# A change to a kernel

A Trainium2 kernel in raw Bass. Each change is traced through the code before it is run; then its result is given, and at the end why.

## The inputs

From the reference program:

~~~python
D_MODEL = 2048
BATCH = 1
SEQ = 256
DEPTH = 2
CHUNK = 64
RMS_EPS = 1e-6
A_HEAD_DIM = 64
A_HEADS = (D_MODEL // 2) // A_HEAD_DIM
A_KV_HEADS = A_HEADS // 4
A_Q_PER_KV = A_HEADS // A_KV_HEADS
A_WIDTH = A_HEADS * A_HEAD_DIM
A_KV_WIDTH = A_KV_HEADS * A_HEAD_DIM
WINDOW = 128
WIN_CHUNKS = WINDOW // CHUNK
BAND = WIN_CHUNKS * CHUNK
GMLP_BLOCK = 128
B_GROUP_DIM = 128
B_GROUPS = (D_MODEL // 2) // B_GROUP_DIM
B_WIDTH = B_GROUPS * B_GROUP_DIM
HYB_IN_WIDTH = A_WIDTH + 2 * A_KV_WIDTH + 2 * B_WIDTH
HYB_MIX_WIDTH = A_WIDTH + B_WIDTH
C_HEAD_DIM = 128
C_HEADS = D_MODEL // C_HEAD_DIM
C_WIDTH = C_HEADS * C_HEAD_DIM
SB_QBLOCK = 128
FFN_HIDDEN = ((8 * D_MODEL // 3 + 255) // 256) * 256
N_EVEN = (DEPTH + 1) // 2
N_ODD = DEPTH // 2
kernel_name = "hybrid_swa_gmlp_stickbreaking_encoder"
_drawn_inputs = setup_inputs
def setup_inputs(seed: int = 0) -> dict:
    key = jax.random.key(seed)
    ks = jax.random.split(key, 20)
    nrm = lambda k, shape, scale: jax.random.normal(k, shape, jnp.float32) * scale
    return {
        "x": nrm(ks[0], (BATCH, SEQ, D_MODEL), 1.0),
        "mixer_norm_w": 1.0 + nrm(ks[1], (DEPTH, D_MODEL), 0.02),
        "ffn_norm_w": 1.0 + nrm(ks[2], (DEPTH, D_MODEL), 0.02),
        "w_ffn_gate": nrm(ks[3], (DEPTH, D_MODEL, FFN_HIDDEN), D_MODEL ** -0.5),
        "w_ffn_up": nrm(ks[4], (DEPTH, D_MODEL, FFN_HIDDEN), D_MODEL ** -0.5),
        "w_ffn_down": nrm(ks[5], (DEPTH, FFN_HIDDEN, D_MODEL), FFN_HIDDEN ** -0.5),
        "hyb_w_in": nrm(ks[6], (N_EVEN, D_MODEL, HYB_IN_WIDTH), D_MODEL ** -0.5),
        "hyb_q_norm_w": 1.0 + nrm(ks[7], (N_EVEN, A_HEAD_DIM), 0.02),
        "hyb_k_norm_w": 1.0 + nrm(ks[8], (N_EVEN, A_HEAD_DIM), 0.02),
        "hyb_sinks": nrm(ks[9], (N_EVEN, A_HEADS), 0.5),
        "hyb_gate_norm_w": 1.0 + nrm(ks[10], (N_EVEN, B_GROUPS, B_GROUP_DIM), 0.02),
        "hyb_w_spatial": nrm(ks[11], (N_EVEN, B_GROUPS, GMLP_BLOCK, GMLP_BLOCK), GMLP_BLOCK ** -0.5),
        "hyb_b_spatial": 1.0 + nrm(ks[12], (N_EVEN, B_GROUPS, GMLP_BLOCK), 0.02),
        "hyb_w_out": nrm(ks[13], (N_EVEN, HYB_MIX_WIDTH, D_MODEL), HYB_MIX_WIDTH ** -0.5),
        "sb_w_qkv": nrm(ks[14], (N_ODD, D_MODEL, 3 * C_WIDTH), D_MODEL ** -0.5),
        "sb_w_out": nrm(ks[15], (N_ODD, C_WIDTH, D_MODEL), C_WIDTH ** -0.5),
    }
def setup_inputs(seed=0):
    import zlib
    import numpy as np
    out = dict(_drawn_inputs(seed))
    spreads = {}
    factors = {'mixer_norm_w': 2.754,
     'ffn_norm_w': 3.141,
     'hyb_q_norm_w': 8.0,
     'hyb_k_norm_w': 8.0,
     'hyb_sinks': 7.168,
     'hyb_gate_norm_w': 7.041,
     'hyb_b_spatial': 6.128}
    for name, (base, spread) in spreads.items():
        noise = np.random.default_rng([zlib.crc32(name.encode()), seed]).standard_normal(out[name].shape)
        drawn = base * np.exp(spread * noise) if base else spread * noise
        out[name] = __import__('jax').numpy.asarray(drawn.astype(out[name].dtype))
    for name, factor in factors.items():
        out[name] = (out[name] * factor).astype(out[name].dtype)
    return out
~~~

## The kernel

This version passes the check below. Parts that the changes do not touch are left out, as marked.

~~~python
from contextlib import ExitStack
import numpy as np
import concourse.bass as bass
import concourse.mybir as mybir
from concourse.alu_op_type import AluOpType as ALU
F32 = mybir.dt.float32
F32R = mybir.dt.float32r
ACTF = mybir.ActivationFunctionType
AX = mybir.AxisListType
P = 128
SEQ = 256
D = 2048
TT = SEQ // P
KT = D // P
CH = 512
FFN = 5632
FK = FFN // P
EPS = 1e-6
A_DIM, A_HEADS, A_KV = 64, 16, 4
A_PER = A_HEADS // A_KV
A_W, A_KVW = A_HEADS * A_DIM, A_KV * A_DIM
CHUNK = 64
B_GROUPS, B_DIM = 8, 128
B_W = B_GROUPS * B_DIM
C_DIM, C_HEADS = 128, 16
GRP = CH // P
IN_W = A_W + 2 * A_KVW + 2 * B_W
FULL = [4] * (KT // 4)
DOWN = [4] * 5 + [2, 2] + [4] * 5
PHASES = [
    ("in", 1, 7, FULL), ("out", 4, 1, FULL), ("up", FFN // CH, 2, FULL), ("down", D // CH, 1, DOWN),
    ("qkv", 4, 3, FULL), ("out", 4, 1, FULL), ("up", FFN // CH, 2, FULL), ("down", D // CH, 1, DOWN),
]
RING = 4
XT_PIECES = [0, 2, 4, 6, 8, 12, 16]
WARM_UP = 14
PIECE_AT = {0: 0, 1: 1, 2: 2, 3: 3, 4: 4, 6: 5}
class Phase:
    def __init__(self, n, unit0, chunk0, turn0):
        self.name, self.count, self.chunks, self.unit_tiles = PHASES[n]
        self.layer = 0 if n < 4 else 1
        self.units = self.chunks * len(self.unit_tiles)
        self.slots = 2 * self.units
        self.per_chunk = 2 * len(self.unit_tiles)
        self.unit0, self.half0, self.chunk0, self.turn0 = unit0, 2 * unit0, chunk0, turn0
        self.turns = {"in": 23, "out": 1, "up": 1, "down": 1 if n < 7 else 0, "qkv": 4}[self.name]
    def half(self, i, s):
        return self.half0 + i * self.slots + s
    def chunk(self, i, c):
        return self.chunk0 + i * self.chunks + c
    def last_half(self, i, c):
        return self.half(i, (c + 1) * self.per_chunk - 1)
    def turn(self, i, k=0):
        return self.turn0 + i * self.turns + k
    def tiles(self, s):
        q = s % self.per_chunk
        n = self.unit_tiles[q // 2] // 2
        return sum(self.unit_tiles[: q // 2]) + (q % 2) * n, n
def make_phases():
    out, unit0, chunk0, turn0 = [], 0, 0, 0
    for n in range(len(PHASES)):
        ph = Phase(n, unit0, chunk0, turn0)
        out.append(ph)
        unit0 += ph.count * ph.units
        if ph.name not in ("out", "down"):
            chunk0 += ph.count * ph.chunks
        turn0 += ph.count * ph.turns
    return out
PH = make_phases()
BLOCKS = 2 * A_KV
BLOCK0 = 22
IN_END = PH[0].slots
def block_start(n):
    return BLOCK0 + 4 * n
IN_TURNS = sorted(
    [(15, "k"), (21, "q0"), (29, "q1"), (45, "gate0"), (50, "mix0"), (IN_END + 1, "gate1"), (IN_END + 4, "mix1")]
    + [(block_start(n) + 5, f"p{n}") for n in range(BLOCKS)]
    + [(block_start(n) + 6, f"o{n}") for n in range(BLOCKS)]
)
IN_TURN = {name: k for k, (_, name) in enumerate(IN_TURNS)}
ROOT = {name: n for n, name in enumerate(["x", "k", "q0", "q1", "g0", "g1", "ffn0", "mix1", "ffn1"])}
SLOPES = [float(np.float32(2.0 ** (-8.0 * (h + 1) / A_HEADS))) for h in range(A_HEADS)]
def roots_per(name):
    return {"x": TT, "k": TT * A_KV, "q0": TT * 8, "q1": TT * 8, "g0": TT * GRP, "g1": TT * GRP}.get(name, TT)
def tails(n, i, first, s, ahead):
    ph, t = PH[n], s - ahead
    out = []
    if not first:
        out.append((ph, i - 1, t + ph.slots))
    elif n:
        out.append((PH[n - 1], PH[n - 1].count - 1, t + PH[n - 1].slots))
    if t >= 0:
        out.append((ph, i, t))
    return out
LOG_EXP_SET = 6
RESIDUAL = {1: (0, 1, "ffn0"), 3: (1, 2, "mix1"), 5: (2, 3, "ffn1"), 7: (3, None, None)}
def diagonal(ap):
    return ap.rearrange("p (b k) -> p b k", b=3)[:, 0:3:2, :]
def build(nc, x, xT, normw, w_gate, w_up, w_down, w_in, qkw, sinks, gnw, ws, bs, w_out0, w_qkv, w_out1,
          ident, dist, tri, strict, out):
    es = ExitStack()
    with es:
        def sem(name):
            return es.enter_context(nc.semaphore(name))
        def sb(name, shape, dt=F32, ctx=None):
            return (ctx or es).enter_context(nc.sbuf_tensor(name, shape, dt))
        x_sb = sb("x_sb", [P, TT, D])
        xT_hi = sb("xT_hi", [P, KT, SEQ], F32R)
        xT_lo = sb("xT_lo", [P, KT, SEQ], F32R)
        raw = sb("raw", [P, RING, 4, CH])
        w_hi = sb("w_hi", [P, RING, 2, CH], F32R)
# ... lines 112 to 117 left out
        strict_sb = sb("strict_sb", [P, P])
        normw_sb = sb("normw_sb", [P, 4, KT])
        sinks_sb = sb("sinks_sb", [P, A_HEADS])
        bs_sb = sb("bs_sb", [P, B_GROUPS])
# ... lines 122 to 133 left out
        with ExitStack() as c0:
            m0_hi = sb("m0_hi", [P, KT, SEQ], F32R, c0)
            m0_lo = sb("m0_lo", [P, KT, SEQ], F32R, c0)
            kv = sb("kv", [P, TT, CH], F32, c0)
            k2 = sb("k2", [P, TT, A_KV, 2, A_DIM], F32, c0)
# ... lines 139 to 146 left out
            with ExitStack() as c1:
                xT_raw = sb("xT_raw", [P, KT, SEQ], F32, c1)
            att = sb("att", [P, 2, A_PER * SEQ], F32, c0)
            gs = sb("gs", [P, TT, CH], F32, c0)
# ... lines 151 to 156 left out
        with ExitStack() as c3:
            m1_hi = sb("m1_hi", [P, KT, SEQ], F32R, c3)
            m1_lo = sb("m1_lo", [P, KT, SEQ], F32R, c3)
            qk1 = sb("qk1", [P, TT, CH], F32, c3)
            v1 = sb("v1", [P, TT, CH], F32, c3)
# ... lines 162 to 168 left out
        acc = es.enter_context(nc.psum_tensor("acc", [P, 2, TT, CH], F32))
        turn = es.enter_context(nc.psum_tensor("turn", [P, 2 * CH], F32))
        zb = es.enter_context(nc.psum_tensor("zb", [P, 2 * CH], F32))
        xt_squares = [kv[:, :, :].rearrange("p a b -> p (a b)"), k2[:, :, :, :, :].rearrange("p a b c d -> p (a b c d)"),
                      v2[:, :, :, :, :].rearrange("p a b c d -> p (a b c d)"), kT[:, :, :].rearrange("p a b -> p (a b)")]
        xt_landed = [sem(f"xt_landed{q}") for q in range(len(XT_PIECES) - 1)]
        first_landed = [sem(f"first_landed{u}") for u in range(2)]
        nw_landed = sem("nw_landed")
# ... lines 177 to 209 left out
        SMALL = [(ident_sb[:], ident), (tri_sb[:], tri), (strict_sb[:], strict), (dist_sb[:], dist),
                 (sinks_sb[:], sinks), (bs_sb[:], bs), (qkw_sb[:, 0:2], qkw), (gnw_sb[:], gnw),
                 (wsT[0:CHUNK], ws[0:CHUNK]), (wsT[CHUNK:P, :, CHUNK:P], ws[CHUNK:P, :, CHUNK:P])]
        def f32(ap):
            return ap.bitcast(F32)
        def lhs(ph):
            if ph.name == "out":
                return (m0_hi, m0_lo) if ph.layer == 0 else (m1_hi, m1_lo)
            return (hT_hi, hT_lo) if ph.name == "down" else (xT_hi, xT_lo)
        def fresh(ph):
            return hid if ph.name == "down" else (kv, qk1)[ph.layer]
        u_col, g_col = A_W + 2 * A_KVW, A_W + 2 * A_KVW + B_W
        IN_COLS = [A_W, 0, CH, g_col, u_col, g_col + CH, u_col + CH]
        def weights(ph, i, c):
            if ph.name == "in":
                return w_in, IN_COLS[c]
            if ph.name == "out":
                return (w_out0, w_out1)[ph.layer], i * CH
            if ph.name == "up":
                return (w_gate, w_up)[c][ph.layer], i * CH
            if ph.name == "down":
                return w_down[ph.layer], i * CH
            return w_qkv, i * CH + c * C_HEADS * C_DIM
        def acc_pair(ph, c):
            return c % 2
        block = es.enter_context(nc.Block())
        @block.sync
        def _(sp):
            def load_x(piece):
                k0, k1 = XT_PIECES[piece:piece + 2]
                sp.dma_start(xT_raw[:, k0:k1, :], xT[:, k0:k1, :]).then_inc(xt_landed[piece], 16)
            for n, ph in enumerate(PH):
                def unit(i, u):
                    c, k = u // len(ph.unit_tiles), u % len(ph.unit_tiles)
                    nk, k0 = ph.unit_tiles[k], sum(ph.unit_tiles[:k])
                    w, col = weights(ph, i, c)
                    src = w.rearrange("(k p) n -> p k n", p=P)[:, k0:k0 + nk, bass.ds(col, CH)]
                    if n == 0 and u in (0, 1):
                        sp.dma_start(raw[:, u, 0:2, :], src[:, 0:2, :]).then_inc(first_landed[u], 16)
                        load_x(2 * u + 1)
# ... lines 250 to 254 left out
                for u in range(ph.units):
                    if n == 0 and u < 4:
                        load_x(u + min(u, 2))
                    unit(0, u)
# ... lines 259 to 267 left out
        def _(pool):
# ... lines 269 to 272 left out
            for dst, src in SMALL:
                pool.dma_start(dst, src).then_inc(small_landed, 16)
            last = PH[-1]
            base = 2 * D // CH * 3
            def store(i):
                pool.wait_ge(x_added, base + 2 * i + 2)
                pool.dma_start(out.rearrange("(t p) d -> p t d", p=P)[:, :, bass.ds(i * CH, CH)],
                               x_sb[:, :, bass.ds(i * CH, CH)]).then_inc(stored, 16)
# ... lines 281 to 284 left out
        def _(act):
            loaded = [None]
            def log_and_exp():
                if loaded[0] != LOG_EXP_SET:
                    act.add_instruction(mybir.InstLoadActFuncSet(name=nc.get_next_instruction_name(), ins=[], outs=[],
                                                                 engine=mybir.EngineType.Activation, act_func_set_id=LOG_EXP_SET))
                loaded[0] = LOG_EXP_SET
            def other_table():
                loaded[0] = None
            act.dma_start(normw_sb[:], normw).then_inc(nw_landed, 16)
            log_and_exp()
            def half(ph, i, s):
                if ph is PH[0] and s in PIECE_AT:
                    piece = PIECE_AT[s]
                    act.wait_ge(xt_landed[piece], 16)
                    if piece == 0:
                        act.wait_ge(nw_landed, 16)
                    for k in range(*XT_PIECES[piece:piece + 2]):
                        ins = nc.scalar.activation(xT_hi[:, k, :], xT_raw[:, k, :], ACTF.Copy, scale=normw_sb[:, 0, k:k + 1])
                    ins.then_inc(xt_hi, 1)
                u = s // 2
                _, nk = ph.tiles(s)
                if ph is PH[0] and s in (0, 2):
                    act.wait_ge(first_landed[u], 16)
                elif s % 2 == 0 or ph is PH[0] and s in (1, 3):
                    act.wait_ge(raw_landed[u % RING], 16 * (ph.unit0 // RING + i * (ph.units // RING) + u // RING + 1))
                if ph is not PH[0] or s >= RING:
                    act.wait_ge(products_done, 2 * (ph.half(i, s) - RING) + 2)
                k = (s % 2) * nk
                nc.scalar.activation(w_hi[:, s % RING, 0:nk, :], raw[:, u % RING, k:k + nk, :], ACTF.Copy).then_inc(hi_ready, 1)
            def take_hi(K, dst, src, scale=None):
                act.wait_ge(turned, K + 1)
                for n, (d, s) in enumerate(zip(dst, src)):
                    if scale is None:
                        ins = nc.scalar.activation(d, s, ACTF.Copy)
                    else:
                        ins = nc.scalar.activation(d, s, ACTF.Copy, scale=scale[n])
                ins.then_inc(act_took, 1)
            def take_root(name):
                r, n = ROOT[name], roots_per(name)
                log_and_exp()
                act.wait_ge(root_var, r + 1)
                nc.scalar.activation(log[:, 0:n], var[:, 0:n], ACTF.Ln).then_inc(root_log, 1)
                act.wait_ge(root_log, r + 1)
                nc.scalar.activation(root[:, 0:n], log[:, 0:n], ACTF.Exp, scale=-0.5).then_inc(root_y, 1)
            def residual(ph, i, t):
                before, row, name = RESIDUAL[PH.index(ph)]
                if row is None:
                    return
                if t == ph.slots:
                    for tt in range(TT):
                        act.wait_ge(x_added, 2 * (before * (D // CH) + i) + tt + 1)
                        nc.scalar.activation(zb[:, tt * CH:(tt + 1) * CH], fresh(ph)[:, tt, :], ACTF.Square,
                                             accum_out=squares[:, tt, bass.ds(i, 1)]).then_inc(squared, 1)
                if t == ph.slots + 1:
                    take_hi(ph.turn(i), [xT_hi[:, bass.ds(i * 4 + k, 1), :] for k in range(4)],
                            [turn[:, k * SEQ:(k + 1) * SEQ] for k in range(4)],
                            [normw_sb[:, row, bass.ds(i * 4 + k, 1)] for k in range(4)])
                if t == ph.slots + 2:
                    nc.scalar.activation(x_sb[:, :, bass.ds(i * CH, CH)], fresh(ph)[:, :, :], ACTF.Copy).then_inc(kept, 1)
                    if isinstance(i, int) and i == ph.count - 1:
                        take_root(name)
            def in_work(t):
                ph = PH[0]
                if 3 <= t <= 6:
                    nc.scalar.activation(xt_squares[t - 3], xT_raw[:, 4 * t - 12:4 * t - 8, :].rearrange("p k t -> p (k t)"),
# ... lines 351 to 381 left out
                for b in range(2):
# ... lines 383 to 396 left out
                    if t == (45, 58)[b]:
                        K = ph.turn(0, IN_TURN[f"gate{b}"])
# ... lines 399 to 406 left out
                for n in range(BLOCKS):
                    s, g, T = block_start(n), n // 2, n % 2
                    W = P * (T + 1)
                    if t == s + 2:
                        log_and_exp()
                        act.wait_ge(top_ready, n + 1)
                        for j in range(A_PER):
                            a = att[:, n % 2, j * W:(j + 1) * W]
                            nc.scalar.activation(a, a, ACTF.Exp, bias=neg_top[:, j:j + 1], accum_out=sums[:, j:j + 1])
                        nc.scalar.activation(sink_e[:, :], sink_e[:, :], ACTF.Exp).then_inc(exp_done, 1)
                    if t == s + 5:
                        w = CH if T else CH // 2
                        take_hi(ph.turn(0, IN_TURN[f"p{n}"]), [pT[:, 0, 0:w]], [turn[:, 0:w]])
                    if t == s + 6:
                        o4 = turn[:, 0:CH].rearrange("p (k o t) -> p k o t", k=2, o=2)
                        take_hi(ph.turn(0, IN_TURN[f"o{n}"]),
                                [m0_hi[o * 64:o * 64 + 64, 2 * g:2 * g + 2, T * P:(T + 1) * P] for o in range(2)],
                                [o4[o * 64:o * 64 + 64, :, o, :] for o in range(2)])
            def up_work(ph, i, t):
                if t == 9:
                    act.wait_ge(acc_read, 2 * ph.chunk(i, 0) + 2)
                    nc.scalar.activation(hid[:, :, :], hid[:, :, :], ACTF.Silu).then_inc(silu_done, 1)
                    other_table()
                if t == ph.slots + 1:
                    take_hi(ph.turn(i), [hT_hi[:, bass.ds(4 * i, 4), :]], [turn[:, :].rearrange("p (k t) -> p k t", k=4)])
            def qkv_work(ph, g, t):
                if t == 9:
                    take_hi(ph.turn(g, 0), [qT1[:, 0:2, :].rearrange("p h t -> p (h t)")], [turn[:, 0:CH]])
                if t == 17:
                    take_hi(ph.turn(g, 1), [kT1[:, 0:2, :].rearrange("p h t -> p (h t)")], [turn[:, 0:CH]])
                zv = zb[:, :].rearrange("p (h c) -> p h c", h=2)[:, :, 0:3 * P]
                for p in range(2):
                    n = 2 * g + p
                    if t == 18 + p:
                        act.wait_ge(z_done, n + 1)
                        nc.scalar.activation(zs[:, p], zv, ACTF.Copy).then_inc(z_copied, 1)
                    if t == 19 + 2 * p:
                        act.wait_ge(z_copied, n + 1)
                        nc.scalar.activation(work[:, p], zs[:, p], ACTF.Abs).then_inc(z_abs, 1)
                    if t == 20 + p:
                        act.wait_ge(z_abs, n + 1)
                        nc.scalar.activation(work[:, p], work[:, p], ACTF.Exp, scale=-1.0).then_inc(z_exp, 1)
                    if t == 20 + 3 * p:
                        act.wait_ge(z_exp, n + 1)
                        nc.scalar.activation(work[:, p], work[:, p], ACTF.Ln, bias=1.0).then_inc(z_log, 1)
                    if t == 22 + 3 * p:
                        act.wait_ge(soft_ready, n + 1)
                        nc.scalar.activation(soft_hi[:, p], soft[:, p], ACTF.Copy).then_inc(soft_rounded, 1)
                    if t == 24 + 3 * p:
                        act.wait_ge(diff_ready, n + 1)
                        nc.scalar.activation(work[:, p], work[:, p], ACTF.Exp).then_inc(w_exp, 1)
                    if t == 26 + 3 * p:
                        take_hi(ph.turn(g, 2 + p), [m1_hi[:, bass.ds(4 * g + 2 * p, 2), :]],
                                [turn[:, 0:CH].rearrange("p (h t) -> p h t", h=2)])
            def between(ph, i, t):
                if ph.name == "in":
                    in_work(t)
                elif ph.name == "up":
                    up_work(ph, i, t)
                elif ph.name == "qkv":
                    qkv_work(ph, i, t)
                else:
                    residual(ph, i, t)
            for n, ph in enumerate(PH):
                def iteration(i, first):
                    for s in range(ph.slots):
                        half(ph, i, s)
                        if n == 0 and s == 16:
                            act.dma_start(x_sb[:], x.rearrange("(t p) d -> p t d", p=P)).then_inc(x_landed, 16)
                        for work_of in tails(n, i, first, s, 2):
                            between(*work_of)
                iteration(0, True)
                if ph.count > 1:
                    with act.Fori(1, ph.count) as i:
                        iteration(i, False)
        @block.vector
        def _(dve):
            links = [0]
            def link(ins):
                links[0] += 1
                ins.then_inc(dve_chain, 1)
                dve.wait_ge(dve_chain, links[0])
            def half(ph, i, s):
                if ph is PH[0] and s in PIECE_AT:
                    piece = PIECE_AT[s]
                    dve.wait_ge(xt_hi, piece + 1)
                    for k in range(*XT_PIECES[piece:piece + 2]):
                        ins = nc.vector.scalar_tensor_tensor(out=xT_lo[:, k, :], in0=xT_raw[:, k, :], scalar=normw_sb[:, 0, k:k + 1],
                                                             in1=f32(xT_hi[:, k, :]), op0=ALU.mult, op1=ALU.subtract)
                    ins.then_inc(xt_lo, 1)
                _, nk = ph.tiles(s)
                k = (s % 2) * nk
                dve.wait_ge(hi_ready, ph.half(i, s) + 1)
                nc.vector.tensor_tensor(w_lo[:, s % RING, 0:nk, :], raw[:, (s // 2) % RING, k:k + nk, :],
                                        f32(w_hi[:, s % RING, 0:nk, :]), ALU.subtract).then_inc(lo_ready, 1)
            def evacuate(ph, i, c, dst, const=None):
                for tt in range(TT):
                    dve.wait_ge(products_done, 2 * ph.last_half(i, c) + tt + 1)
                    if const is None:
                        ins = nc.vector.tensor_scalar(dst[:, tt, :], acc[:, acc_pair(ph, c), tt, :], rstd[:, tt:tt + 1], None, ALU.mult)
                    else:
                        ins = nc.vector.tensor_scalar(dst[:, tt, :], acc[:, acc_pair(ph, c), tt, :], rstd[:, tt:tt + 1], const,
                                                      ALU.mult, ALU.mult)
                    ins.then_inc(acc_read, 1)
            def give_var(name, sums_in, width):
                n = roots_per(name)
                if sums_in is not None:
                    shape = sums_in.shape
                    dst = var[:, 0:n]
                    if len(shape) == 4:
                        dst = dst.rearrange("p (t h) -> p t h", t=shape[1])
                    link(nc.vector.tensor_reduce(dst, sums_in, AX.X, ALU.add))
                nc.vector.tensor_scalar(var[:, 0:n], var[:, 0:n], 1.0 / width, EPS, ALU.mult, ALU.add).then_inc(root_var, 1)
            def refine(name, dst=None):
                n = roots_per(name)
                y, v, w = root[:, 0:n], var[:, 0:n], step[:, 0:n]
                dve.wait_ge(root_y, ROOT[name] + 1)
                link(nc.vector.tensor_tensor(w, v, y, ALU.mult))
                link(nc.vector.tensor_tensor(w, w, y, ALU.mult))
                link(nc.vector.tensor_scalar(w, w, -0.5, 1.5, ALU.mult, ALU.add))
                link(nc.vector.tensor_tensor(y if dst is None else dst, y, w, ALU.mult))
            def take_lo(K, dst, src, hi, scale=None):
                dve.wait_ge(act_took, K + 1)
                for n, (d, s, h) in enumerate(zip(dst, src, hi)):
                    if scale is None:
                        ins = nc.vector.tensor_tensor(d, s, f32(h), ALU.subtract)
                    else:
                        ins = nc.vector.scalar_tensor_tensor(out=d, in0=s, scalar=scale[n], in1=f32(h), op0=ALU.mult, op1=ALU.subtract)
                ins.then_inc(dve_took, 1)
            def take(K, dst, src, scale=None):
                dve.wait_ge(turned, K + 1)
                if scale is None:
                    nc.vector.tensor_copy(dst, src).then_inc(dve_took, 1)
                else:
                    nc.vector.tensor_scalar(dst, src, scale, None, ALU.mult).then_inc(dve_took, 1)
            def leave(ph, i, c):
                if ph.name == "in":
                    if c == 1:
                        dve.wait_ge(v_ready, 1)
                    evacuate(ph, i, c, [kv, qs, qs, gs, us, gs, us][c])
                elif ph.name == "qkv":
                    if c == 0:
                        evacuate(ph, i, c, qk1, C_DIM ** -0.5)
                    else:
                        evacuate(ph, i, c, (qk1, v1)[c - 1])
                elif ph.name == "up":
                    if c == 0:
                        evacuate(ph, i, c, hid)
                        return
                    dve.wait_ge(silu_done, ph.layer * ph.count + i + 1)
                    for tt in range(TT):
                        dve.wait_ge(products_done, 2 * ph.last_half(i, 1) + tt + 1)
                        nc.vector.scalar_tensor_tensor(out=hid[:, tt, :], in0=acc[:, 1, tt, :], scalar=rstd[:, tt:tt + 1],
                                                       in1=hid[:, tt, :], op0=ALU.mult, op1=ALU.mult).then_inc(acc_read, 1)
                else:
                    before, row, _ = RESIDUAL[PH.index(ph)]
                    dve.wait_ge(kept, 1 + (D // CH) * before + (0 if row is None else i))
                    for tt in range(TT):
                        dve.wait_ge(products_done, 2 * ph.last_half(i, 0) + tt + 1)
                        xs = x_sb[:, tt, bass.ds(i * CH, CH)]
                        dst = xs if row is None else fresh(ph)[:, tt, :]
                        nc.vector.tensor_tensor(dst, acc[:, 0, tt, :], xs, ALU.add).then_inc(x_added, 1)
            def residual(ph, i, t):
                before, row, name = RESIDUAL[PH.index(ph)]
                if row is None:
                    return
                if t == ph.slots + 1:
                    take_lo(ph.turn(i), [xT_lo[:, bass.ds(i * 4 + k, 1), :] for k in range(4)],
                            [turn[:, k * SEQ:(k + 1) * SEQ] for k in range(4)],
                            [xT_hi[:, bass.ds(i * 4 + k, 1), :] for k in range(4)],
                            [normw_sb[:, row, bass.ds(i * 4 + k, 1)] for k in range(4)])
                if isinstance(i, int) and i == ph.count - 1:
                    if t == ph.slots + 2:
                        dve.wait_ge(squared, 2 * (before + 1) * (D // CH))
                        give_var(name, squares[:, :, :], D)
                    if t == ph.slots + 3:
                        refine(name, rstd[:, :])
            def in_work(t):
                ph = PH[0]
                if 5 <= t <= 7:
                    dve.wait_ge(xt_squared, t - 3)
# ... lines 588 to 659 left out
                for n in range(BLOCKS):
                    s, g, T = block_start(n), n // 2, n % 2
                    W = P * (T + 1)
# ... lines 663 to 665 left out
                        for j in range(A_PER):
                            at = (j % 2) * CH + (j // 2) * W
                            ins = nc.vector.scalar_tensor_tensor(out=a[:, j, :], in0=dist_sb[:, T * P:T * P + W],
                                                                 scalar=SLOPES[A_PER * g + j], in1=zb[:, at:at + W],
                                                                 op0=ALU.mult, op1=ALU.add)
                        ins.then_inc(logits_read, 1)
                    if t == s + 1:
                        sk = sinks_sb[:, A_PER * g:A_PER * (g + 1)]
                        dve.wait_ge(logits_read, n + 1)
                        link(nc.vector.tensor_reduce(top[:, :], a, AX.X, ALU.max))
                        link(nc.vector.tensor_tensor(top[:, :], top[:, :], sk, ALU.max))
                        nc.vector.tensor_tensor(sink_e[:, :], sk, top[:, :], ALU.subtract)
                        nc.vector.tensor_scalar(neg_top[:, :], top[:, :], -1.0, None, ALU.mult).then_inc(top_ready, 1)
                    if t == s + 3:
                        dve.wait_ge(exp_done, n + 1)
                        link(nc.vector.tensor_tensor(sums[:, :], sums[:, :], sink_e[:, :], ALU.add))
                        link(nc.vector.reciprocal(inv[:, :], sums[:, :]))
                        nc.vector.tensor_tensor(a, a, inv[:, :].unsqueeze(2).to_broadcast([P, A_PER, W]), ALU.mult).then_inc(p_ready, 1)
                    if t == s + 5:
                        if T:
                            take(ph.turn(0, IN_TURN[f"p{n}"]), pT[:, 1, :], turn[:, CH:2 * CH])
                        else:
                            take(ph.turn(0, IN_TURN[f"p{n}"]), pT[:, 0, CH // 2:CH], turn[:, CH:CH + CH // 2])
                    if t == s + 6:
                        o4 = turn[:, 0:CH].rearrange("p (k o t) -> p k o t", k=2, o=2)
                        at = [(slice(o * 64, o * 64 + 64), slice(2 * g, 2 * g + 2), slice(T * P, (T + 1) * P)) for o in range(2)]
                        take_lo(ph.turn(0, IN_TURN[f"o{n}"]), [m0_lo[w] for w in at],
                                [o4[o * 64:o * 64 + 64, :, o, :] for o in range(2)], [m0_hi[w] for w in at])
            def up_work(ph, i, t):
                if t == 17:
                    hv = hT_hi[:, bass.ds(4 * i, 4), :]
                    take_lo(ph.turn(i), [hT_lo[:, bass.ds(4 * i, 4), :]], [turn[:, :].rearrange("p (k t) -> p k t", k=4)], [hv])
            def qkv_work(ph, g, t):
                if t == 9:
                    take(ph.turn(g, 0), qT1[:, 2:4, :].rearrange("p h t -> p (h t)"), turn[:, CH:2 * CH])
                if t == 17:
                    take(ph.turn(g, 1), kT1[:, 2:4, :].rearrange("p h t -> p (h t)"), turn[:, CH:2 * CH])
                zv = zb[:, :].rearrange("p (h c) -> p h c", h=2)[:, :, 0:3 * P]
                for p in range(2):
                    n = 2 * g + p
                    if t == 21 + 3 * p:
                        dve.wait_ge(z_log, n + 1)
                        nc.vector.scalar_tensor_tensor(out=soft[:, p], in0=zs[:, p], scalar=0.0, in1=work[:, p],
                                                       op0=ALU.max, op1=ALU.add).then_inc(soft_made, 1)
                        dve.wait_ge(soft_made, n + 1)
                        for h in range(2):
                            d = diagonal(soft[:, p, h])
                            ins = nc.vector.tensor_tensor(d, d, strict_sb[:, :].unsqueeze(1).to_broadcast([P, 2, P]), ALU.mult)
                        ins.then_inc(soft_ready, 1)
                    if t == 22 + 3 * p:
                        dve.wait_ge(soft_rounded, n + 1)
                        nc.vector.tensor_tensor(soft_lo[:, p], soft[:, p], f32(soft_hi[:, p]), ALU.subtract).then_inc(soft_split, 1)
                    if t == 23 + 3 * p:
                        dve.wait_ge(sum_done, n + 1)
                        nc.vector.tensor_tensor(work[:, p], zs[:, p], zv, ALU.subtract).then_inc(diff_ready, 1)
                    if t == 25 + 3 * p:
                        dve.wait_ge(w_exp, n + 1)
                        for h in range(2):
                            d = diagonal(work[:, p, h])
                            ins = nc.vector.scalar_tensor_tensor(out=d, in0=d, scalar=1.0,
                                                                 in1=strict_sb[:, :].unsqueeze(1).to_broadcast([P, 2, P]),
                                                                 op0=ALU.min, op1=ALU.mult)
                        ins.then_inc(w_ready, 1)
                    if t == 26 + 3 * p:
                        at = (slice(None), bass.ds(4 * g + 2 * p, 2), slice(None))
                        take_lo(ph.turn(g, 2 + p), [m1_lo[at]], [turn[:, 0:CH].rearrange("p (h t) -> p h t", h=2)], [m1_hi[at]])
            def between(ph, i, t):
                if ph.name == "in":
                    in_work(t)
                elif ph.name == "up":
                    up_work(ph, i, t)
                elif ph.name == "qkv":
                    qkv_work(ph, i, t)
                else:
                    residual(ph, i, t)
            for n, ph in enumerate(PH):
                def iteration(i, first):
                    for s in range(ph.slots):
                        for w, j, t in tails(n, i, first, s, 2):
                            if w is PH[0] and t == 11:
                                leave(w, j, 0)
                            elif t and t % w.per_chunk == 0 and t <= w.slots and not (w is PH[0] and t == 8):
                                leave(w, j, t // w.per_chunk - 1)
                        half(ph, i, s)
                        for work_of in tails(n, i, first, s, 2):
                            between(*work_of)
                iteration(0, True)
                if ph.count > 1:
                    with dve.Fori(1, ph.count) as i:
                        iteration(i, False)
            leave(PH[-1], PH[-1].count - 1, 0)
        @block.tensor
        def _(pe):
            def stationary_ready(n, s):
                ph = PH[n]
                if n == 0:
                    if s in PIECE_AT:
                        pe.wait_ge(xt_lo, PIECE_AT[s] + 1)
                    return
                prev = PH[n - 1]
                k0, nk = ph.tiles(s)
                if n == 1:
                    K = prev.turn(0, IN_TURN[f"o{2 * s + 1}" if s < 4 else f"mix{(s - 4) // 2}"])
                elif n == 5:
                    K = prev.turn(s // 2, 2 + s % 2)
                else:
                    K = prev.turn((k0 + nk - 1) // 4)
                pe.wait_ge(dve_took, K + 1)
            def accumulator_free(n, i, c, tt, first):
                ph = PH[n]
                if ph.name == "in":
                    if c >= 2:
                        pe.wait_ge(acc_read, 2 * ph.chunk(0, c - 2) + tt + 1)
                elif ph.name in ("out", "down"):
                    if first:
                        i0, c0 = {1: (0, 6), 3: (PH[2].count - 1, 0), 5: (PH[4].count - 1, 2), 7: (PH[6].count - 1, 0)}[n]
                        pe.wait_ge(acc_read, 2 * PH[n - 1].chunk(i0, c0) + tt + 1)
                    else:
                        pe.wait_ge(x_added, 2 * (RESIDUAL[n][0] * (D // CH) + i - 1) + tt + 1)
                elif first and c == 0:
                    pe.wait_ge(x_added, 2 * ((RESIDUAL[n - 1][0] + 1) * (D // CH) - 1) + tt + 1)
                elif c == 2:
                    pe.wait_ge(acc_read, 2 * ph.chunk(i, 0) + tt + 1)
                elif not first:
                    pe.wait_ge(acc_read, 2 * ph.chunk(i - 1, 2 if ph.chunks == 3 and c == 0 else c) + tt + 1)
            def half(n, i, s, first):
                ph = PH[n]
                c, q = s // ph.per_chunk, s % ph.per_chunk
                k0, nk = ph.tiles(s)
                hi, lo = lhs(ph)
                if first and c == 0:
                    stationary_ready(n, s)
                pe.wait_ge(lo_ready, ph.half(i, s) + 1)
                for tt in range(TT):
                    if q == 0:
                        accumulator_free(n, i, c, tt, first)
                    dst = acc[:, acc_pair(ph, c), tt, :]
                    for k in range(nk):
                        h, l = hi[:, k0 + k, tt * P:(tt + 1) * P], lo[:, k0 + k, tt * P:(tt + 1) * P]
                        wh, wl = w_hi[:, s % RING, k, :], w_lo[:, s % RING, k, :]
                        nc.tensor.matmul(dst, h, wh, start=q == 0 and k == 0, stop=False)
                        nc.tensor.matmul(dst, h, wl, start=False, stop=False)
                        ins = nc.tensor.matmul(dst, l, wh, start=False, stop=q == ph.per_chunk - 1 and k == nk - 1)
                    ins.then_inc(products_done, 1)
            def turn_free(K):
                if isinstance(K, int) and K == 0:
                    return
                pe.wait_ge(act_took, K)
                pe.wait_ge(dve_took, K)
            def turn_tiles(K, tiles):
                turn_free(K)
                for at, src in tiles:
                    ins = nc.tensor.transpose(turn[:, at:at + P], src, ident_sb[:, :])
                ins.then_inc(turned, 1)
            def turn_chunk(K, src):
                turn_tiles(K, [(k * SEQ + tt * P, src[:, tt, k * P:(k + 1) * P]) for k in range(4) for tt in range(TT)])
            def residual(ph, i, t):
                before, row, _ = RESIDUAL[PH.index(ph)]
                if row is not None and t == ph.slots + 1:
                    pe.wait_ge(x_added, 2 * (before * (D // CH) + i) + 2)
                    turn_chunk(ph.turn(i), fresh(ph))
            def in_work(t):
                ph = PH[0]
                if t == 9:
                    pe.wait_ge(xt_summed, 3)
# ... lines 831 to 857 left out
                for n in range(BLOCKS):
                    s, g, T = block_start(n), n // 2, n % 2
                    W = P * (T + 1)
                    if t == s:
                        K = ph.turn(0, IN_TURN["q0" if g < 2 else "q1"]) + 1
# ... lines 863 to 869 left out
                                                   kT[o:o + 64, g, 0:W], start=True, stop=True)
                        ins.then_inc(logits_done, 1)
                    if t == s + 5:
                        pe.wait_ge(p_ready, n + 1)
                        a = att[:, n % 2, :]
                        if T:
                            tiles = [(k * CH + j * P, a[:, j * W + k * P:j * W + (k + 1) * P]) for k in range(2) for j in range(A_PER)]
                        else:
                            tiles = [((j // 2) * CH + (j % 2) * P, a[:, j * W:(j + 1) * W]) for j in range(A_PER)]
                        turn_tiles(ph.turn(0, IN_TURN[f"p{n}"]), tiles)
                    if t == s + 6:
                        pe.wait_ge(v_ready, 1)
                        turn_free(ph.turn(0, IN_TURN[f"o{n}"]))
                        for k in range(T + 1):
                            ins = nc.tensor.matmul(turn[:, 0:CH], v2[:, k, g].rearrange("p o d -> p (o d)"), pT[:, k, :],
                                                   start=k == 0, stop=k == T)
                        ins.then_inc(turned, 1)
            def up_work(ph, i, t):
                if t == ph.slots + 1:
                    pe.wait_ge(acc_read, 2 * ph.chunk(i, 1) + 2)
                    turn_chunk(ph.turn(i), hid)
            def qkv_work(ph, g, t):
                if t in (9, 17):
                    c = (t - 9) // 8
                    pe.wait_ge(acc_read, 2 * ph.chunk(g, c) + 2)
                    turn_chunk(ph.turn(g, c), qk1)
                for p in range(2):
                    n = 2 * g + p
                    if t == 18 + p:
                        pe.wait_ge(act_took, ph.turn(g, 1) + 1)
                        pe.wait_ge(dve_took, ph.turn(g, 1) + 1)
                        if p:
                            pe.wait_ge(z_copied, n)
                        elif not (isinstance(g, int) and g == 0):
                            pe.wait_ge(diff_ready, n)
                        for h in range(2):
                            kh, qh = kT1[:, 2 * p + h, :], qT1[:, 2 * p + h, :]
                            nc.tensor.matmul(zb[:, h * CH:h * CH + SEQ], kh[:, 0:P], qh[:, :], start=True, stop=True)
                            ins = nc.tensor.matmul(zb[:, h * CH + SEQ:h * CH + SEQ + P], kh[:, P:], qh[:, P:], start=True, stop=True)
                        ins.then_inc(z_done, 1)
                    if t == 23 + 3 * p:
                        if isinstance(g, int) and g == 0:
                            pe.wait_ge(masks_rounded, 1)
                        pe.wait_ge(soft_split, n + 1)
                        if p:
                            pe.wait_ge(diff_ready, n)
                        else:
                            pe.wait_ge(z_copied, n + 2)
                        for h in range(2):
                            z = zb[:, h * CH:h * CH + 3 * P]
                            nc.tensor.matmul(z, tri_r[:, :], soft_hi[:, p, h, :], start=True, stop=False)
                            nc.tensor.matmul(z, tri_r[:, :], soft_lo[:, p, h, :], start=False, stop=False)
                            nc.tensor.matmul(z[:, P:2 * P], ones_r[:, :], soft_hi[:, p, h, 2 * P:], start=False, stop=False)
                            ins = nc.tensor.matmul(z[:, P:2 * P], ones_r[:, :], soft_lo[:, p, h, 2 * P:], start=False, stop=True)
                        ins.then_inc(sum_done, 1)
                    if t == 26 + 3 * p:
                        pe.wait_ge(w_ready, n + 1)
                        pe.wait_ge(acc_read, 2 * ph.chunk(g, 2) + 2)
                        turn_free(ph.turn(g, 2 + p))
                        for h in range(2):
                            col = (2 * p + h) * C_DIM
                            o = turn[:, h * SEQ:(h + 1) * SEQ]
                            nc.tensor.matmul(o, v1[:, 0, col:col + C_DIM], work[:, p, h, 0:2 * P], start=True, stop=False)
                            ins = nc.tensor.matmul(o[:, P:], v1[:, 1, col:col + C_DIM], work[:, p, h, 2 * P:], start=False, stop=True)
                        ins.then_inc(turned, 1)
            def between(ph, i, t):
                if ph.name == "in":
                    in_work(t)
                elif ph.name == "up":
                    up_work(ph, i, t)
                elif ph.name == "qkv":
                    qkv_work(ph, i, t)
                else:
                    residual(ph, i, t)
            pe.wait_ge(cleared, 1)
            for _ in range(WARM_UP):
                nc.tensor.matmul(turn[:, 0:P], ones_sb[:, :], ones_sb[:, :], start=True, stop=True)
            for n, ph in enumerate(PH):
                def iteration(i, first):
                    for s in range(ph.slots):
                        for work_of in tails(n, i, first, s, 0):
                            between(*work_of)
                        half(n, i, s, first)
                iteration(0, True)
                if ph.count > 1:
                    with pe.Fori(1, ph.count) as i:
                        iteration(i, False)
def shape_constants():
    r = np.arange(P)
    dist = np.zeros((P, 3 * P), np.float32)
    for tile, cols in ((0, slice(0, P)), (1, slice(P, 3 * P))):
        q = tile * P + r[:, None]
        k = np.arange(P * (tile + 1))[None, :]
        band = (k // CHUNK <= q // CHUNK) & (k // CHUNK > q // CHUNK - 128 // CHUNK)
        dist[:, cols] = np.where(band, -np.abs(q - k), -1e30)
    return {
# ... lines 966 to 970 left out
def kernel(x, mixer_norm_w, ffn_norm_w, w_ffn_gate, w_ffn_up, w_ffn_down, hyb_w_in, hyb_q_norm_w, hyb_k_norm_w,
# ... lines 972 to 974 left out
    def lay(a):
        return np.ascontiguousarray(np.asarray(a))
    def feature_major(w):
        return np.asarray(w).reshape(KT, P).T
    x2 = np.asarray(x)[0]
    qw, kw = np.asarray(hyb_q_norm_w)[0], np.asarray(hyb_k_norm_w)[0]
    arrays = {
        "x": lay(x2),
        "xT": lay(x2.T.reshape(KT, P, SEQ).transpose(1, 0, 2)),
        "normw": lay(np.stack([feature_major(w[layer]) for layer in range(2) for w in (mixer_norm_w, ffn_norm_w)], axis=1)),
        "w_gate": lay(w_ffn_gate), "w_up": lay(w_ffn_up), "w_down": lay(w_ffn_down),
# ... lines 986 to 995 left out
    aps = {n: nc.dram_tensor(f"in_{n}", a.shape, mybir.dt.from_np(a.dtype), kind="ExternalInput").ap() for n, a in arrays.items()}
    out = nc.dram_tensor("out_0", (SEQ, D), F32, kind="ExternalOutput").ap()
# ... lines 998 to 1001 left out
~~~

## The check

Each version is built for the chip and then run in the instruction-level simulator with its race detector on. The run must end, and the outputs must be finite and agree with the reference within bounds. A version can fail by a data race, a semaphore race, a deadlock, NaN or inf, wrong values, a read of memory that it has not written, or a refusal by the build. The simulator fills memory that was never written with NaN and refuses most reads of bytes that still belong to an earlier tile.

## Change 1, to the kernel above

~~~diff
--- before.py
+++ after.py
@@ -449,13 +449,13 @@
                     if t == 20 + 3 * p:
                         act.wait_ge(z_exp, n + 1)
                         nc.scalar.activation(work[:, p], work[:, p], ACTF.Ln, bias=1.0).then_inc(z_log, 1)
-                    if t == 22 + 3 * p:
+                    if t == 22 + 4 * p:
                         act.wait_ge(soft_ready, n + 1)
                         nc.scalar.activation(soft_hi[:, p], soft[:, p], ACTF.Copy).then_inc(soft_rounded, 1)
-                    if t == 24 + 3 * p:
+                    if t == 24 + 4 * p:
                         act.wait_ge(diff_ready, n + 1)
                         nc.scalar.activation(work[:, p], work[:, p], ACTF.Exp).then_inc(w_exp, 1)
-                    if t == 26 + 3 * p:
+                    if t == 26 + 4 * p:
                         take_hi(ph.turn(g, 2 + p), [m1_hi[:, bass.ds(4 * g + 2 * p, 2), :]],
                                 [turn[:, 0:CH].rearrange("p (h t) -> p h t", h=2)])
             def between(ph, i, t):
@@ -703,7 +703,7 @@
                 zv = zb[:, :].rearrange("p (h c) -> p h c", h=2)[:, :, 0:3 * P]
                 for p in range(2):
                     n = 2 * g + p
-                    if t == 21 + 3 * p:
+                    if t == 21 + 4 * p:
                         dve.wait_ge(z_log, n + 1)
                         nc.vector.scalar_tensor_tensor(out=soft[:, p], in0=zs[:, p], scalar=0.0, in1=work[:, p],
                                                        op0=ALU.max, op1=ALU.add).then_inc(soft_made, 1)
@@ -712,13 +712,13 @@
                             d = diagonal(soft[:, p, h])
                             ins = nc.vector.tensor_tensor(d, d, strict_sb[:, :].unsqueeze(1).to_broadcast([P, 2, P]), ALU.mult)
                         ins.then_inc(soft_ready, 1)
-                    if t == 22 + 3 * p:
+                    if t == 22 + 4 * p:
                         dve.wait_ge(soft_rounded, n + 1)
                         nc.vector.tensor_tensor(soft_lo[:, p], soft[:, p], f32(soft_hi[:, p]), ALU.subtract).then_inc(soft_split, 1)
-                    if t == 23 + 3 * p:
+                    if t == 23 + 4 * p:
                         dve.wait_ge(sum_done, n + 1)
                         nc.vector.tensor_tensor(work[:, p], zs[:, p], zv, ALU.subtract).then_inc(diff_ready, 1)
-                    if t == 25 + 3 * p:
+                    if t == 25 + 4 * p:
                         dve.wait_ge(w_exp, n + 1)
                         for h in range(2):
                             d = diagonal(work[:, p, h])
@@ -726,7 +726,7 @@
                                                                  in1=strict_sb[:, :].unsqueeze(1).to_broadcast([P, 2, P]),
                                                                  op0=ALU.min, op1=ALU.mult)
                         ins.then_inc(w_ready, 1)
-                    if t == 26 + 3 * p:
+                    if t == 26 + 4 * p:
                         at = (slice(None), bass.ds(4 * g + 2 * p, 2), slice(None))
                         take_lo(ph.turn(g, 2 + p), [m1_lo[at]], [turn[:, 0:CH].rearrange("p (h t) -> p h t", h=2)], [m1_hi[at]])
             def between(ph, i, t):
@@ -907,7 +907,7 @@
                             nc.tensor.matmul(zb[:, h * CH:h * CH + SEQ], kh[:, 0:P], qh[:, :], start=True, stop=True)
                             ins = nc.tensor.matmul(zb[:, h * CH + SEQ:h * CH + SEQ + P], kh[:, P:], qh[:, P:], start=True, stop=True)
                         ins.then_inc(z_done, 1)
-                    if t == 23 + 3 * p:
+                    if t == 23 + 4 * p:
                         if isinstance(g, int) and g == 0:
                             pe.wait_ge(masks_rounded, 1)
                         pe.wait_ge(soft_split, n + 1)
@@ -922,7 +922,7 @@
                             nc.tensor.matmul(z[:, P:2 * P], ones_r[:, :], soft_hi[:, p, h, 2 * P:], start=False, stop=False)
                             ins = nc.tensor.matmul(z[:, P:2 * P], ones_r[:, :], soft_lo[:, p, h, 2 * P:], start=False, stop=True)
                         ins.then_inc(sum_done, 1)
-                    if t == 26 + 3 * p:
+                    if t == 26 + 4 * p:
                         pe.wait_ge(w_ready, n + 1)
                         pe.wait_ge(acc_read, 2 * ph.chunk(g, 2) + 2)
                         turn_free(ph.turn(g, 2 + p))
~~~

### Trace

1. The hunks, in order. All retime only head pair p=1 of `qkv_work`; p=0 keeps its slots because `4 * 0 = 3 * 0`.
 - ACT: `soft_hi` copy 25→26 (`soft_ready`, `soft_rounded`); Exp on `work` 27→28 (`diff_ready`, `w_exp`); `take_hi` of `turn` into `m1_hi` 29→30 (`turned`, `act_took`).
 - DVE: `soft` and mask 24→25 (`z_log`, `soft_made`, `soft_ready`).
 - DVE: `soft_lo` 25→26 (`soft_rounded`, `soft_split`); `work = zs - zv` 26→27 (reads PSUM `zb`; `sum_done`, `diff_ready`).
 - DVE: clamp and mask 28→29 (`w_exp`, `w_ready`).
 - DVE: `take_lo` into `m1_lo` 29→30 (`act_took`, `dve_took`).
 - PE: cumulative sums into `zb` 26→27 (`soft_split`, `sum_done`).
 - PE: value matmuls into `turn` 29→30 (`w_ready`, `turned`).
 No operand, shape or semaphore is added.

2. How a t becomes an issue slot. For "qkv", `chunks` is 3 and FULL has 4 entries, so units = 12, `slots` = 24, `per_chunk` = 8. `tails(n, i, first, s, ahead)` forms `t = s - ahead`, gives the current iteration `t` and the preceding one `t + 24`. ACT and DVE call it with ahead 2, PE with ahead 0. Within one group, ACT and DVE therefore run work t at slot t + 2 counted from the group's start, PE at slot t.

3. ACT hunk against the DVE order, group 0, first trip. n = 1 for p=1. DVE t=25 first does p=0's clamp (waits `w_exp` 1, ACT t=24), then p=1's `soft` (waits `z_log` 2, from ACT t=23, unchanged). ACT t=26 does p=0's `take_hi`, then the `soft_hi` copy on `soft_ready` 2. Could p=0's `take_hi` block it? Its `turned` comes from PE t=26, whose `w_ready` 1 was given by DVE at t=25 before p=1's `soft`. No cycle.

4. DVE t=26 and PE t=27. DVE t=26 does p=0's `take_lo`, then `soft_lo` on `soft_rounded` 2. PE at slot 27 waits `soft_split` 2, which DVE issues at slot 28 after its own weight half 28. Does that half need PE to go further? ACT half 28 waits `products_done, 2 * (ph.half(i, s) - RING) + 2`, that is, half 24 complete; PE before its half 27 has finished 26. It closes, with the same distance as before (26 against slot 27).

5. Diff, Exp, clamp. DVE t=27 (slot 29) waits `sum_done` 2 from PE slot 27. ACT t=28 (slot 30) waits `diff_ready` 2. DVE t=29 (slot 31) waits `w_exp` 2. PE slot 30 waits `w_ready` 2; DVE half 31 needs half 27's products, done by PE before slot 30. `turn_free(ph.turn(g, 3))` needs both takes of turn(g, 2), at t=26. All are met.

6. Is `zb` still safe? PE's p=1 sums wait `diff_ready, n`, so p=0's DVE read of `zb` has finished. The next group's `zb` write at t=18 waits `diff_ready, n` with n = 2g, which now comes from t=27 of the previous group, relative slot 29 on DVE against PE slot 42. The wait carries it whatever the timing.

7. Are `work[:, 1]`, `zs[:, 1]`, `soft_hi[:, 1]` and `v1` safe against the next group? ACT's `take_hi` at t=30 waits `turned`, so PE's read of `work` has completed before ACT's later Abs at next-group t=21. `zs` is rewritten only after `z_done`, itself after `diff_ready`. `soft_hi` is rewritten after ACT passed that same `turned`, after PE's sums; matmuls complete in program order, as the Trainium skill's page "TensorE: Matmul & The Clock Gate" states. `v1` is next written at t=24 of the following group, after `products_done` that PE gives long after slot 30. No race appears.

8. Does turn order survive? In the next group PE runs turn(g, 3) at s=6 (24+6=30) and turn(g+1, 0) at t=9, s=9. ACT and DVE reach t=30 at s=8, t=9 at s=11. Order holds; groups 0, 1 and 2 complete, since the next group has 24 slots and previous-group t covers 22..45.

9. Last trip, g=3. Its tail runs inside phase 5, "out": `("out", 4, 1, FULL)`, so units = 4 and `slots` = 8. `tails` yields `(PH[n - 1], PH[n - 1].count - 1, t + PH[n - 1].slots)` only while `first`. For ACT and DVE, s = 0..7 gives t = -2..5, plus 24: 22..29. The call stops at t=29. Is t=30 reached anywhere else? The next iteration has `first` False and appends `(ph, i - 1, ...)`, phase 5 itself; later phases name only their own predecessor. So `if t == 26 + 4 * p` with p=1 never holds for g=3 on ACT or DVE: those two takes are not issued at all. The old value 29 fell exactly on the last slot.

10. PE, ahead 0, has t = 24..31, so t=30 is reached at s=6. Its `w_ready` 8 comes from DVE t=29, s=7, whose half 7 needs only half 3's products. The value matmuls run and `turned` rises to turn(3, 3) + 1.

11. Who waits for the missing takes? PE in `half(5, 0, 7, True)` calls `stationary_ready(5, 7)`: `K = prev.turn(s // 2, 2 + s % 2)` = turn(3, 3), then `pe.wait_ge(dve_took, K + 1)`. `dve_took` stands at K = turn(3, 3), its last increment being turn(3, 2)'s. Could a later take supply the missing count? The next DVE take is phase 5's `residual` at t=9, which waits `act_took`; the ACT take waits `turned` for the next turn, which PE issues only after half 7. DVE is held earlier too: `leave` at t=8 waits `products_done` of half 7. ACT's weight halves soon wait for the same products. No increment can come, so PE stands.

12. Does anything go wrong before that? The unwritten heads 14 and 15's last pair of `m1_hi`/`m1_lo` would be read by half 7, but the wait comes before its matmuls. ACT's Square into `zb` waits `x_added`, which is not reached.

13. Weighing: the orders within and between groups close, while the dropped last takes block PE on every schedule, in phase 5 at s=7. The forecast is a deadlock on `dve_took`, with ACT and DVE stalled behind `products_done`; no race or bad read is met first.

Verdict before the run: it deadlocks (chance of passing: 2 in 100).

### Result

The version deadlocked.

~~~text
DeadlockException: Deadlock detected!
simulate(): machine quiescent with 5 timeline(s) still parked — deadlock:
  Core 0: DVE waits for PE, PE waits for DVE.
  The program has branches, so an instruction said to be still to come may never run.
  Core 0: DVE is stuck at I-10395 (FusedRegOps, just before kernel.py:568): products_done (Sem123) is 926 and must be >= 927. PE I-8704 (Matmult, kernel.py:808) would add 1, but comes 6 instructions after I-8698, where PE is stuck; 177 more instructions would add to it.
  Core 0: PE is stuck at I-8698 (EventSemaphore, just before kernel.py:806): dve_took (Sem127) is 57 and must be >= 58. DVE I-4801 (TensorScalarPtr, kernel.py:534) would add 1, but comes 21 instructions after I-10395, where DVE is stuck; 3 more instructions would add to it.
  Core 0: PL is stuck at I-1009 (DMACopy, kernel.py:279): x_added (Sem128) is 16 and must be >= 26. DVE I-4714 (TensorTensor, kernel.py:568) would add 1, but comes 1 instruction after I-10395, where DVE is stuck; 7 more instructions would add to it.
  Core 0: SP is stuck at I-10145 (FusedRegOps, just before kernel.py:254): lo_ready (Sem122) is 466 and must be >= 468. DVE I-4695 (TensorTensor, kernel.py:500) adds 1 on each pass of its loop, and DVE is stuck in that loop at I-10395; 87 more instructions would add to it.
  Core 0: ACT is stuck at I-10296 (FusedRegOps, just before kernel.py:337): x_added (Sem128) is 16 and must be >= 17. DVE I-4714 (TensorTensor, kernel.py:568) would add 1, but comes 1 instruction after I-10395, where DVE is stuck; 7 more instructions would add to it.
~~~

## Trying a fix

Steps 9 to 11 found it. PE I-8698 wants `dve_took` 58, which is `turn(3, 3) + 1`; it is 57. DVE I-10395 waits for `products_done` 927 from PE's blocked half. Both last takes must be issued by t=29, so only those two lines return to `26 + 3 * p`.

~~~diff
--- before.py
+++ after.py
@@ -456,5 +456,5 @@
                         act.wait_ge(diff_ready, n + 1)
                         nc.scalar.activation(work[:, p], work[:, p], ACTF.Exp).then_inc(w_exp, 1)
-                    if t == 26 + 4 * p:
+                    if t == 26 + 3 * p:
                         take_hi(ph.turn(g, 2 + p), [m1_hi[:, bass.ds(4 * g + 2 * p, 2), :]],
                                 [turn[:, 0:CH].rearrange("p (h t) -> p h t", h=2)])
@@ -727,5 +727,5 @@
                                                                  op0=ALU.min, op1=ALU.mult)
                         ins.then_inc(w_ready, 1)
-                    if t == 26 + 4 * p:
+                    if t == 26 + 3 * p:
                         at = (slice(None), bass.ds(4 * g + 2 * p, 2), slice(None))
                         take_lo(ph.turn(g, 2 + p), [m1_lo[at]], [turn[:, 0:CH].rearrange("p (h t) -> p h t", h=2)], [m1_hi[at]])
~~~

ACT and DVE reach t=29 at slot 31, after PE's value matmuls at slot 30. The new risk is one shared DVE slot: the clamp must precede `take_lo`, and it does in code order. Its half 31 needs only half 27's products, so `w_ready`, `turned`, `act_took` and `dve_took` follow in turn before PE's half 31. The existing waits still order every buffer, so a pass is likely. Chance of passing: 95 in 100.

The patched version passed the check.

The pass confirms the named cause and shows that no second fault lay behind it in the simulator; the patched version was not run on a chip. The patch cures the fault: p=1's two takes are emitted for the last group too. It gives up the later slot for those two takes, so DVE's clamp and `take_lo` now share t=29. Neither hunk was tested alone.

## Why change 1 failed

The deciding rule comes from the code: `tails` hands ACT and DVE the preceding phase only while `first` holds, so work whose t lies past that reach is dropped. Before the change, p=1's last t fitted this reach exactly.

A chip would be harmed too (not run): the increments of `act_took` and `dve_took` for `turn(3, 3)` are absent from the program, and the Trainium skill's page "Debugging Trainium Hangs" lists unsatisfiable semaphore waits as a cause of hangs.

The trace in hindsight. The forecast before the run was right, and step 9 decided it: "The call stops at t=29".

Step 11 errs in "ACT's weight halves soon wait for the same products". ACT's half 10 needs only half 6's products; at the same slot the Square then waits for `x_added` 17, so half 11 is never reached. Step 13's "ACT and DVE stalled behind `products_done`" holds for ACT only through DVE: ACT waits on `x_added`, which DVE would raise. Step 12 had named ACT's real wait.

The pass of the patched version bears out the retimed sums, Exp and clamp of steps 4 to 6, which the patch leaves in place. Step 9 rests on printed lines alone; the declarations of `work`, `zs` and `soft_hi`, which step 7 uses, are in left-out lines.

To carry over. When work is moved to a later t in a software-pipelined schedule like this one, compute the largest t that the tail reaches for the last group on each engine's own `ahead`, and check that every equality test on t still falls inside it.
